# A change to a kernel

A Trainium2 kernel in Tile. Each change is traced through the code before it is run; then its result is given, and at the end why.

## The inputs

From the reference program:

~~~python
D_MODEL = 2048
BATCH = 1
SEQ = 256
DEPTH = 2
CHUNK = 64
Q_BLOCK = 128
N_MIXERS = 2
CONV_WIDTH = 31
N_HEADS = 16
QK_NOPE_DIM = 128
QK_ROPE_DIM = 64
V_HEAD_DIM = 128
Q_LORA_RANK = 512
KV_LORA_RANK = 512
D_FF = 4 * D_MODEL
ROPE_THETA = 10000.0
NORM_EPS = 1e-6
LN_EPS = 1e-5
N_CONV_LAYERS = (DEPTH + 1) // 2
N_MLA_LAYERS = DEPTH // 2
kernel_name = "hybrid_conformer_conv_mla_sqrelu_trunk"
_drawn_inputs = setup_inputs
def setup_inputs(seed: int = 0) -> dict:
    key = jax.random.key(seed)
    ks = iter(jax.random.split(key, 32))
    f32 = jnp.float32
    def dense(shape, fan_in):
        return jax.random.normal(next(ks), shape, f32) * (fan_in ** -0.5)
    def gain(shape):
        return 1.0 + 0.02 * jax.random.normal(next(ks), shape, f32)
    def bias(shape):
        return 0.02 * jax.random.normal(next(ks), shape, f32)
    Nc, Nm, D = N_CONV_LAYERS, N_MLA_LAYERS, D_MODEL
    x = jax.random.normal(next(ks), (BATCH, SEQ, D), f32)
    positions = jnp.broadcast_to(jnp.arange(SEQ, dtype=jnp.int32)[None, :], (BATCH, SEQ))
    return {
        "x": x,
        "positions": positions,
        "norm_mixer_g": gain((DEPTH, D)),
        "norm_mlp_g": gain((DEPTH, D)),
        "conv_w_pw1": dense((Nc, D, 2 * D), D),
        "conv_b_pw1": bias((Nc, 2 * D)),
        "conv_w_dw": dense((Nc, CONV_WIDTH, D), CONV_WIDTH),
        "conv_b_dw": bias((Nc, D)),
        "conv_ln_g": gain((Nc, D)),
        "conv_ln_b": bias((Nc, D)),
        "conv_w_pw2": dense((Nc, D, D), D),
        "conv_b_pw2": bias((Nc, D)),
        "mla_w_in": dense((Nm, D, Q_LORA_RANK + KV_LORA_RANK + QK_ROPE_DIM), D),
        "mla_q_norm_g": gain((Nm, Q_LORA_RANK)),
        "mla_kv_norm_g": gain((Nm, KV_LORA_RANK)),
        "mla_w_q_up": dense((Nm, Q_LORA_RANK, N_HEADS * (QK_NOPE_DIM + QK_ROPE_DIM)), Q_LORA_RANK),
        "mla_w_kv_up": dense((Nm, KV_LORA_RANK, N_HEADS * (QK_NOPE_DIM + V_HEAD_DIM)), KV_LORA_RANK),
        "mla_w_o": dense((Nm, N_HEADS * V_HEAD_DIM, D), N_HEADS * V_HEAD_DIM),
        "mlp_w1": dense((DEPTH, D, D_FF), D),
        "mlp_w2": dense((DEPTH, D_FF, D), D_FF),
        "final_norm_g": gain((D,)),
    }
def setup_inputs(seed=0):
    import zlib
    import numpy as np
    out = dict(_drawn_inputs(seed))
    spreads = {}
    factors = {'norm_mixer_g': 4.019,
     'conv_b_pw1': 4.105,
     'conv_ln_g': 3.94,
     'conv_ln_b': 4.626,
     'conv_b_pw2': 2.671,
     'mla_q_norm_g': 8.0,
     'mla_kv_norm_g': 8.0,
     'final_norm_g': 2.905}
    for name, (base, spread) in spreads.items():
        noise = np.random.default_rng([zlib.crc32(name.encode()), seed]).standard_normal(out[name].shape)
        drawn = base * np.exp(spread * noise) if base else spread * noise
        out[name] = __import__('jax').numpy.asarray(drawn.astype(out[name].dtype))
    for name, factor in factors.items():
        out[name] = (out[name] * factor).astype(out[name].dtype)
    return out
~~~

## The kernel

This version passes the check below. Parts that the changes do not touch are left out, as marked.

~~~python
import math
from contextlib import ExitStack
from fractions import Fraction
import concourse.bass as bass
import concourse.tile as tile
from concourse import mybir
from concourse._compat import with_exitstack
from concourse.masks import make_identity
F32 = mybir.dt.float32
F32R = mybir.dt.float32r
BF16 = mybir.dt.bfloat16
I32 = mybir.dt.int32
AF = mybir.ActivationFunctionType
ALU = mybir.AluOpType
AX = mybir.AxisListType
P = 128
D = 2048
KC = D // P
T = 2
S = T * P
FF = 4 * D
NB = 512
NNB = D // NB
W = 31
PAD = W - 1
H = 16
DN = 128
DR = 64
DV = 128
QR = 512
KR = 512
CHUNK = 64
HALVES = 2
PAD_CONST = 24
PAD_SMALL = 32
PAD_RIGHT = 48
PAD_KV = 8
PAD_O = 56
WB = 6
LOOK = WB // 2 - 1
PE_TAPS = (3, 3, 3, 3)
PE_MORE = (3, 16)
LEAD = 4
REST = (16, 12)
N_WARM = 14
N_WARM_LN = (8, 26, 14)
EPS = 1e-6
LN_EPS = 1e-5
SCALE = (DN + DR) ** -0.5
NEG = -1.0e30
TWO_PI = 2.0 * math.pi
def two_pi_parts(n, bits=6):
    rest = Fraction("6.283185307179586476925286766559005768394338798750")
    parts, lsb = [], Fraction(1, 8)
    for _ in range(n):
        q = (rest // lsb) * lsb
        parts.append(float(q))
        rest -= q
        lsb /= 1 << bits
    return parts
PI_PARTS = two_pi_parts(9)
# ... lines 62 to 88 left out
):
    nc = tc.nc
    PSUM = bass.MemoryType.PSUM
    const = ctx.enter_context(tc.tile_pool(name="const", bufs=1))
    main = ctx.enter_context(tc.tile_pool(name="main", bufs=1))
    wpool = ctx.enter_context(tc.tile_pool(name="wpool", bufs=2))
    small = ctx.enter_context(tc.tile_pool(name="small", bufs=2))
    psum, psum_cx = {}, [ExitStack()]
    def repool(name, **banks):
        psum_cx[0].close()
        psum_cx[0] = ExitStack()
        for kind, n in banks.items():
            psum[kind] = psum_cx[0].enter_context(tc.tile_pool(name=kind + name, bufs=n, space=PSUM, reuse_waits="tile"))
    ctx.callback(lambda: psum_cx[0].close())
    const.tile([P, PAD_CONST], F32, name="pad_const")
    small.tile([P, PAD_SMALL], F32, tag="pad_small", name="pad_small", bufs=1)
    edge = ctx.enter_context(tc.tile_pool(name="edge", bufs=1, side="right"))
    pad_right = edge.tile([P, PAD_RIGHT], F32, name="pad_right")
    nc.gpsimd.memset(pad_right, 0.0)
    uid = [0]
    def nm(s):
        uid[0] += 1
        return f"{s}_{uid[0]}"
    def acc_tile():
        return psum["acc"].tile([P, NB], F32, tag="acc", name=nm("acc"))
    def tr_tile():
        return psum["tr"].tile([P, NB], F32, tag="tr", name=nm("tr"))
    def load(srcs, nj):
        raw = wpool.tile([P, nj, sum(src.shape[-1] for src in srcs)], F32, tag="raw", name=nm("raw"), bufs=3)
        at = 0
        for src in srcs:
            nc.sync.dma_start(raw[:, :, at : at + src.shape[-1]], src)
            at += src.shape[-1]
        return raw
    def split_half(raw, h, eng):
        _, nj, cols = raw.shape
        js = slice(h * nj // 2, (h + 1) * nj // 2)
        hi = wpool.tile([P, nj // 2, cols], F32R, tag="hi", name=nm("hi"), bufs=WB)
        lo = wpool.tile([P, nj // 2, cols], F32R, tag="lo", name=nm("lo"), bufs=WB)
        nc.scalar.activation(hi, raw[:, js, :], AF.Copy)
        eng.tensor_tensor(lo, raw[:, js, :], hi.bitcast(F32), op=ALU.subtract)
        return hi, lo
    def split(raw, eng):
        half = raw.shape[1] // 2
        parts = [split_half(raw, h, eng) for h in range(2)]
        def at_j(j):
            hi, lo = parts[j // half]
            return hi[:, j % half, :], lo[:, j % half, :]
        return at_j
    def load_split(srcs, nj):
        return split(load(srcs, nj), nc.vector)
    def rows(w, k0, nk, c0, n):
        return w[k0 * P : (k0 + nk) * P, c0 : c0 + n].rearrange(
            "(j p) n -> p j n", p=P
        )
    def mm3(ps, sh, sl, mh, ml, start, stop):
        nc.tensor.matmul(ps, sh, mh, start=start, stop=False)
        nc.tensor.matmul(ps, sl, mh, start=False, stop=False)
        nc.tensor.matmul(ps, sh, ml, start=False, stop=stop)
    def hi_part(ps, hi, scale=1.0):
        nc.scalar.activation(hi, ps, AF.Copy, scale=scale)
    def lo_part(ps, hi, lo, scale=None):
        if scale is None:
            nc.vector.tensor_tensor(lo, ps, hi.bitcast(F32), op=ALU.subtract)
        else:
            nc.vector.scalar_tensor_tensor(
                out=lo, in0=ps, scalar=scale, in1=hi.bitcast(F32), op0=ALU.mult, op1=ALU.subtract
            )
    def rsqrt(ms, n, eps, name):
        v = small.tile([P, n], F32, tag=f"v{name}", name=nm("v"))
        y = small.tile([P, n], F32, tag=f"y{name}", name=nm("y"))
        t = small.tile([P, n], F32, tag=f"t{name}", name=nm("t"))
        nc.vector.tensor_scalar(v, ms, scalar1=eps, scalar2=None, op0=ALU.add)
        nc.scalar.activation(t, v, AF.Sqrt)
        nc.vector.reciprocal(y, t)
        nc.vector.tensor_tensor(t, y, y, op=ALU.mult)
        nc.vector.tensor_tensor(t, t, v, op=ALU.mult)
        nc.vector.tensor_scalar(t, t, scalar1=-0.5, scalar2=1.5, op0=ALU.mult, op1=ALU.add)
        nc.vector.tensor_tensor(y, y, t, op=ALU.mult)
        return y
    def warm(fn):
        w = small.tile([P, 1], F32, tag="warm", name=nm("warm"))
        nc.scalar.activation(w, ident[:, 0:1], fn)
    def keep_warm(src, n):
        pt = acc_tile()
        for i in range(n):
            nc.tensor.transpose(pt[:, i % 4 * P : (i % 4 + 1) * P], src, ident)
    def rms_rstd(ssq, n_parts, dim, name):
        ms = small.tile([P, T], F32, tag=f"ms{name}", name=nm("ms"))
        if n_parts > 1:
            nc.vector.tensor_reduce(ms, ssq, axis=AX.X, op=ALU.add)
            nc.vector.tensor_scalar(ms, ms, scalar1=1.0 / dim, scalar2=None, op0=ALU.mult)
        else:
            nc.vector.tensor_scalar(ms, ssq[:, :, 0], scalar1=1.0 / dim, scalar2=None, op0=ALU.mult)
        return rsqrt(ms, T, EPS, name)
    def to_T(src, k0, hi, lo, gain, pt=None):
        pt = pt if pt is not None else tr_tile()
        for j in range(2):
            for t in range(T):
                nc.tensor.transpose(
                    pt[:, j * S + t * P : j * S + (t + 1) * P],
                    src[:, t, (k0 + j) * P : (k0 + j + 1) * P],
                    ident,
                )
        ps = [pt[:, j * S : (j + 1) * S] for j in range(2)]
        for j in range(2):
            hi_part(ps[j], hi(k0 + j), gain[:, k0 + j : k0 + j + 1])
        for j in range(2):
            lo_part(ps[j], hi(k0 + j), lo(k0 + j), gain[:, k0 + j : k0 + j + 1])
    repool("c", acc=4, tr=2, sum=2)
    xs = main.tile([P, T, D], F32, name="xs")
# ... lines 200 to 207 left out
    ident = const.tile([P, P], F32, name="ident")
    make_identity(nc, ident)
    def stage_rows(pool, srcs, queue):
        stage = pool.tile([P, P], F32, tag="stage", name=nm("stage"), bufs=6)
        at = 0
        for v, r in srcs:
            queue.dma_start(stage[at : at + r, :], v.rearrange("a (c p) -> (a c) p", p=P))
            at += r
        return stage
    def turn(dst, stage):
        n = dst.shape[-1]
        pt = tr_tile()
        nc.tensor.transpose(pt[:, :n], stage[:n, :], ident[:n, :n])
        nc.vector.tensor_copy(dst, pt[:, :n])
    n_vecs, n_vecs2 = (sum(r for _, r in v) for v in (vec_rows, vec_rows2))
    vecs = const.tile([P, n_vecs], F32, name="vecs")
    vecs2 = const.tile([P, n_vecs2], F32, name="vecs2")
# ... lines 225 to 229 left out
    def right_pool(name, bufs):
        xt_cx[0].close()
        xt_cx[0] = ExitStack()
        return xt_cx[0].enter_context(tc.tile_pool(name=name, bufs=bufs, side="right", reuse_waits="tile"))
    ctx.callback(lambda: xt_cx[0].close())
    def open_xt(name):
        pool = right_pool(name, 1)
        xt[:] = [
            pool.tile([P, KC // NNB, 2 * S], F32R, name=nm("xt")) for _ in range(NNB)
        ]
# ... lines 240 to 243 left out
    scratch = main.tile([P, NB], F32, name="scratch")
    xh_kt = lambda k, t: xh(k)[:, t * P : (t + 1) * P]
    xl_kt = lambda k, t: xl(k)[:, t * P : (t + 1) * P]
    def residual_stage(last, gain, r_scale=None):
        ssq = small.tile([P, T, NNB], F32, tag="ssq", name=nm("ssq")) if last else None
        def add(n, ps, t):
            sl = slice(n * NB, (n + 1) * NB)
            if r_scale is None:
                nc.vector.tensor_tensor(xs[:, t, sl], ps[t], xs[:, t, sl], op=ALU.add)
            else:
                nc.vector.scalar_tensor_tensor(
                    out=xs[:, t, sl], in0=ps[t], scalar=r_scale[:, t : t + 1], in1=xs[:, t, sl],
                    op0=ALU.mult, op1=ALU.add,
                )
        def prepare(n, only=None):
            sl = slice(n * NB, (n + 1) * NB)
            if last:
                if gain is not None:
                    for j in range(2):
                        to_T(xs, 4 * n + 2 * j, xh, xl, gain)
                for t in range(T) if only is None else [only]:
                    nc.scalar.activation(scratch, xs[:, t, sl], AF.Square, accum_out=ssq[:, t, n : n + 1])
        return ssq, add, prepare
    def product_A(w, k_lo, nk, hi, lo, add, prepare, blocks=range(NNB), due=(), finish=None, before=None):
        due = list(due)
        for n in blocks:
            ps = [acc_tile() for _ in range(T)]
            n_end = 3 if finish is not None and n == blocks[-1] else 0
            wjs = []
            def products(u, t):
                for j in range(4):
                    k = 4 * u + j
                    mm3(ps[t], hi(k, t), lo(k, t), *wjs[u](j), k == 0, k == nk - 1)
            for u in range(nk // 4):
                wjs.append(load_split([rows(w, k_lo + 4 * u, 4, n * NB, NB)], 4))
                if u < nk // 4 - n_end:
                    for j in range(4):
                        k = 4 * u + j
                        for t in range(T):
                            mm3(ps[t], hi(k, t), lo(k, t), *wjs[u](j), k == 0, k == nk - 1)
                while due:
                    prepare(due.pop(0))
                if u == 0 and n_end:
                    before()
            if n_end:
                for t in range(T):
# ... lines 290 to 293 left out
                    finish(t)
            else:
                for t in range(T):
                    add(n, ps, t)
                due.append(n)
        while due:
            prepare(due.pop(0))
    def mlp(layer, ssq, next_gain, finish=None, before=None):
        with ExitStack() as cx:
            mp = cx.enter_context(tc.tile_pool(name=f"mp{layer}", bufs=1, reuse_waits="tile"))
            nkh = FF // P // HALVES
            r2 = small.tile([P, T], F32, tag="r2", name=nm("r2"))
            nssq = None
            for hf in range(HALVES):
                hh, hl = [], []
                for g in range(nkh // 4):
                    ps = [acc_tile() for _ in range(4)]
# ... lines 311 to 320 left out
                    gh = mp.tile([P, 4, S], F32R, tag="gh", name=nm("gh"), bufs=nkh // 4)
                    gl = mp.tile([P, 4, S], F32R, tag="gl", name=nm("gl"), bufs=nkh // 4)
                    for b2 in range(2):
                        v = mp.tile([P, 2, S], F32, tag="v", name=nm("v"), bufs=2)
                        for b in range(2):
                            o = ps[2 * b2 + b]
                            nc.scalar.activation(v[:, b, :], o[:, S:], AF.Copy)
                            nc.vector.tensor_tensor(v[:, b, :], o[:, :S], v[:, b, :], op=ALU.add)
                        nc.vector.scalar_tensor_tensor(out=v, in0=v, scalar=0.0, in1=v, op0=ALU.max, op1=ALU.mult)
                        bs = slice(2 * b2, 2 * b2 + 2)
                        nc.scalar.activation(gh[:, bs, :], v, AF.Copy)
                        nc.vector.tensor_tensor(gl[:, bs, :], v, gh[:, bs, :].bitcast(F32), op=ALU.subtract)
                    hh.append(gh)
                    hl.append(gl)
                if hf == 0:
                    r = rms_rstd(ssq, NNB, D, "n")
                    nc.vector.tensor_tensor(r2, r, r, op=ALU.mult)
                nssq, add, prepare = residual_stage(hf == HALVES - 1, next_gain, r2)
                product_A(
                    mlp_w2[layer],
                    hf * nkh,
                    nkh,
                    lambda k, t: hh[k // 4][:, k % 4, t * P : (t + 1) * P],
                    lambda k, t: hl[k // 4][:, k % 4, t * P : (t + 1) * P],
                    add,
                    prepare,
                    finish=(lambda t: finish(nssq, t)) if finish is not None and hf == HALVES - 1 else None,
                    before=lambda: before(nssq),
                )
            return nssq
    with ExitStack() as cx:
        cv = cx.enter_context(tc.tile_pool(name="cv", bufs=1, reuse_waits="tile"))
        cv2 = cx.enter_context(tc.tile_pool(name="cv2", bufs=2, reuse_waits="tile"))
# ... lines 354 to 357 left out
        NW = W * KC // 4
        w_dw = const.tile([P, W * KC], F32, name="w_dw")
        vecs_rows = stage_rows(cv, vec_rows, nc.scalar)
        xn = cv.tile([P, T, D], F32, tag="tok", name="xn")
        b2 = cv.tile([P, D], F32, name="b2")
        cn = cv.tile([P, T, D], F32, tag="tok", name="cn")
        sh = cv.tile([P, KC, S], F32R, name="sh")
        sl_ = cv.tile([P, KC, S], F32R, name="sl_")
        stats = cv.tile([P, T, KC // 2, 6], F32, name="stats")
        UC = 2
        NU = UC * KC
        raws, wjs = {}, {}
        def conv_load(n):
            if n < NU:
                c, k = n // UC, n % UC * 8
                raws[n] = load(
                    [rows(conv_w_pw1[0], k, 8, c * P, P), rows(conv_w_pw1[0], k, 8, D + c * P, P)], 8
                )
            elif n < NU + KC // 2:
                raws[n] = load([rows(conv_w_pw2[0], 2 * (n - NU), 2, 0, 2 * NB)], 2)
        def conv_half(n, h):
            if n < NU + KC // 2:
                wjs[n, h] = split_half(raws[n], h, nc.gpsimd if 0 < n + h and n < NU + 2 else nc.vector)
        def conv_split(n):
            conv_half(n, 0)
            conv_half(n, 1)
        def conv_w(n, j):
            half = raws[n].shape[1] // 2
            hi, lo = wjs[n, j // half]
            return hi[:, j % half, :], lo[:, j % half, :]
        def conv_mm(c, k0, nk=4):
            for k in range(k0, k0 + nk):
                wh, wl = conv_w(UC * c + k // 8, k % 8)
                for b in range(2):
                    bs = slice(b * P, (b + 1) * P)
                    o = pss[c][b][:, :S]
                    nc.tensor.matmul(o, wh[:, bs], xh(k), start=k == 0, stop=False)
                    nc.tensor.matmul(o, wh[:, bs], xl(k), start=False, stop=False)
                    nc.tensor.matmul(o, wl[:, bs], xh(k), start=False, stop=k == KC - 1)
        pss, ubs, pcs, cas, cts = {}, {}, {}, {}, {}
        n_pe = lambda c: 0 if c == 0 else PE_TAPS[c % 4] + {KC - 2: PE_MORE[0], KC - 1: PE_MORE[1]}.get(c, 0)
        rest = lambda c: {KC - 2: REST[1], KC - 1: 0}.get(c, REST[0])
        tap = lambda c, w: w_dw[:, w * KC + c : w * KC + c + 1]
        def sum_tile():
            return psum["sum"].tile([P, NB], F32, tag="sum", name=nm("sum"))
        def glu(c):
            ub = ubs[c] = cv2.tile([P, PAD + S], F32, tag="ub", name=nm("ub"), bufs=3)
            nc.gpsimd.memset(ub[:, 0:PAD], 0.0)
            sg = cv2.tile([P, S], F32, tag="sg", name=nm("sg"))
            va, ga = pss.pop(c)
            nc.scalar.activation(sg, ga[:, :S], AF.Sigmoid, bias=b_pw1[:, KC + c : KC + c + 1])
            nc.vector.scalar_tensor_tensor(
                out=ub[:, PAD:], in0=va[:, :S], scalar=b_pw1[:, c : c + 1], in1=sg, op0=ALU.add, op1=ALU.mult
            )
        def diag(c, w):
            dg = cv2.tile([P, P], F32, tag="dg", name=nm("dg"), bufs=16)
            nc.scalar.activation(dg, ident, AF.Copy, scale=tap(c, w))
            return dg
        def pe_taps(c, dgs):
            pc = pcs[c] = sum_tile()[:, :S]
            for w in range(n_pe(c)):
                if w == len(dgs):
                    dgs.append(diag(c, w))
                nc.tensor.matmul(pc, dgs[w], ubs[c][:, w : w + S], start=w == 0, stop=w == n_pe(c) - 1)
            left[c] = list(range(n_pe(c), W))
            if 0 < c < KC - 1:
                nc.scalar.activation(pc, pc, AF.Identity, bias=b_dw[:, c : c + 1])
            elif c:
                pcs[c], last_sum[:] = acc_tile()[:, :S], [pc]
        left, last_sum = {}, []
        def ca_part(c):
            if c // 2 not in cas:
                cas[c // 2] = cv2.tile([P, 2, S], F32, tag="ca", name=nm("ca"))
            return cas[c // 2][:, c % 2, :]
        def dve_tap(c):
            w = left[c].pop(0)
            out = pcs[c]
            if c in (0, KC - 1) and w == n_pe(c):
# ... lines 436 to 438 left out
                )
                return
            if c == KC - 1:
                if not left[c]:
                    half = cv2.tile([P, S], F32, tag="half", name=nm("half"), bufs=1)
# ... lines 444 to 446 left out
                    nc.vector.tensor_tensor(ca_part(c), last_sum[0], half, op=ALU.add)
                    return
            elif not left[c]:
                out = ca_part(c)
# ... lines 451 to 453 left out
        def dve_taps(c, rest, fill):
            n = 0
            while len(left[c]) > rest or left.get(c - 1):
                if left.get(c - 1):
                    dve_tap(c - 1)
                if n < LEAD and c < KC - 1 and left.get(c - 1):
                    if fill:
                        fill.pop(0)()
                elif len(left[c]) > rest:
                    dve_tap(c)
                n += 1
            while fill:
                fill.pop(0)()
        def to_tokens(c):
            if c % 2 == 0:
                cts[c // 2] = tr_tile()
            ct = cts[c // 2]
            for t in range(T):
                q = 2 * t + c % 2
                nc.tensor.transpose(
                    ct[:, q * P : (q + 1) * P], cas[c // 2][:, c % 2, t * P : (t + 1) * P], ident
                )
        def ln_stats(c):
            fill = []
            if c % 2 == 1:
                ct = cts.pop(c // 2)
                for t in range(T):
                    fill.append(
                        lambda t=t: nc.vector.bn_stats(stats[:, t, c // 2, :], ct[:, t * S : (t + 1) * S])
                    )
                fill.append(lambda: nc.scalar.activation(
                    cn[:, :, (c - 1) * P : (c + 1) * P], ct.rearrange("p (t n) -> p t n", t=T), AF.Copy
                ))
            return fill
        conv_load(0)
        conv_load(1)
        w_rows = []
        for i in range(4):
            w_rows.append(cv.tile([P, P], F32, tag="stage", name=nm("stage"), bufs=6))
# ... lines 493 to 497 left out
        with tc.manual_schedule():
            warm(AF.Sqrt)
            xst = cv.tile([P, NNB, 6], F32, name="xst")
            xsq = cv.tile([P, 2], F32, name="xsq")
            xmv = cv.tile([P, 2], F32, name="xmv")
            ms0 = cv.tile([P, T], F32, name="ms0")
            for h in range(2):
                hs = slice(h * D // 2, (h + 1) * D // 2)
                nc.scalar.activation(xn[:, 1, hs], xs[:, 1, hs], AF.Square, accum_out=xsq[:, h : h + 1])
            for n in range(NNB):
                nc.vector.bn_stats(xst[:, n, :], xs[:, 0, n * NB : (n + 1) * NB])
# ... lines 509 to 517 left out
            def norm0(n):
                for t in range(T):
                    nc.vector.tensor_scalar(
                        xn[:, t, n * NB : (n + 1) * NB], xs[:, t, n * NB : (n + 1) * NB],
                        scalar1=r0[:, t : t + 1], scalar2=None, op0=ALU.mult,
                    )
            def turn0(n):
                for j in range(2):
                    pt = acc_tile() if n == 2 else sum_tile() if n == 1 else None
                    to_T(xn, 4 * n + 2 * j, xh, xl, g_mix[0], pt)
            for n in range(NNB):
# ... lines 529 to 550 left out
            for c in range(1, KC + 1):
                n = UC * c
                conv_load(n + 3)
                glu(c - 1)
                fills += ln_stats(c - 4) if c > 3 else []
                fill, fills = fills[: 1 + c % 2], fills[1 + c % 2 :]
                if c < KC:
# ... lines 558 to 574 left out
                if 2 <= c < 2 + T * NNB:
                    t, i = divmod(c - 2, NNB)
                    sl = slice(i * NB, (i + 1) * NB)
                    nc.gpsimd.tensor_tensor(xs[:, t, sl], xs[:, t, sl], b2[:, sl], op=ALU.add)
            warm(AF.Sqrt)
            keep_warm(ident, N_WARM_LN[0])
# ... lines 581 to 587 left out
            mv = small.tile([P, T, 2], F32, tag="mv", name=nm("mv"))
# ... lines 589 to 594 left out
            def ln_norm(jj):
                ks = slice(2 * jj * P, (2 * jj + 2) * P)
                for t in range(T):
                    nc.vector.tensor_scalar(
                        cn[:, t, ks], cn[:, t, ks], scalar1=mv[:, t, 0:1], scalar2=rl[:, t : t + 1],
                        op0=ALU.subtract, op1=ALU.mult,
                    )
            def ln_swish(jj):
# ... lines 603 to 616 left out
                ks = slice(2 * jj, 2 * jj + 2)
                nc.scalar.activation(sh[:, ks, :], sp, AF.Copy)
                nc.vector.tensor_tensor(sl_[:, ks, :], sp, sh[:, ks, :].bitcast(F32), op=ALU.subtract)
            sh_kt = lambda k, t: sh[:, k, t * P : (t + 1) * P]
            sl_kt = lambda k, t: sl_[:, k, t * P : (t + 1) * P]
            NP = KC // 2
            for jj in range(3):
# ... lines 624 to 641 left out
        ssq, add, prepare = residual_stage(True, g_mlp[0])
# ... lines 643 to 646 left out
    HR = DR // 2
    with tc.tile_pool(name="rt", bufs=1, reuse_waits="tile") as rt:
        pos_i = rt.tile([P, T], I32, name="pos_i")
        nc.scalar.dma_start(pos_i, positions[0].rearrange("(t p) -> p t", p=P))
        pos = rt.tile([P, T], F32, name="pos")
        nc.vector.tensor_copy(pos, pos_i)
        fr = rt.tile([P, HR], F32, name="fr")
        nc.scalar.dma_start(fr, inv_freq[0:1, :].partition_broadcast(P))
        an = rt.tile([P, T, HR], F32, name="an")
        for t in range(T):
            nc.vector.tensor_scalar(an[:, t, :], fr, scalar1=pos[:, t : t + 1], scalar2=None, op0=ALU.mult)
        MAGIC = 1.5 * 2.0**23
        BIG = 2048.0
        k1 = rt.tile([P, T, HR], F32, name="k1")
        k2 = rt.tile([P, T, HR], F32, name="k2")
        an2 = rt.tile([P, T, HR], F32, name="an2")
        def turns(dst, src, unit):
            nc.vector.tensor_scalar(
                dst, src, scalar1=1.0 / (TWO_PI * unit), scalar2=MAGIC, op0=ALU.mult, op1=ALU.add
            )
            nc.vector.tensor_scalar(dst, dst, scalar1=MAGIC, scalar2=unit, op0=ALU.subtract, op1=ALU.mult)
        def off(dst, src, k, i):
            nc.vector.scalar_tensor_tensor(
                out=dst, in0=k, scalar=-PI_PARTS[i], in1=src, op0=ALU.mult, op1=ALU.add
            )
        turns(k1, an, BIG)
# ... lines 673 to 686 left out
        off(an, an, k2, 4)
        off(an, an, k1, 8)
        nc.vector.tensor_scalar(
            an, an, scalar1=3.1415925, scalar2=-3.1415925, op0=ALU.min, op1=ALU.max
        )
        sin = const.tile([P, T, HR], F32, name="sin")
        cos = const.tile([P, T, HR], F32, name="cos")
        nc.scalar.activation(sin, an, AF.Sin)
        nc.scalar.activation(an2, an, AF.Abs)
        nc.vector.tensor_scalar(an2, an2, scalar1=-1.0, scalar2=math.pi / 2, op0=ALU.mult, op1=ALU.add)
        nc.scalar.activation(cos, an2, AF.Sin)
    ssq = mlp(0, ssq, g_mix[1])
    with ExitStack() as cx:
        at = cx.enter_context(tc.tile_pool(name="at", bufs=1, reuse_waits="tile"))
        at2 = cx.enter_context(tc.tile_pool(name="at2", bufs=2, reuse_waits="tile"))
        def rope(dst, src, t, nh):
            a, b = src[:, :, 0:HR], src[:, :, HR:DR]
            cb = cos[:, t : t + 1, :].broadcast_to([P, nh, HR])
            sb = sin[:, t : t + 1, :].broadcast_to([P, nh, HR])
            m = [at2.tile([P, 4, HR], F32, tag=f"m{i}", name=nm("m"), bufs=1)[:, :nh, :] for i in range(4)]
            nc.vector.tensor_tensor(m[0], a, cb, op=ALU.mult)
            nc.vector.tensor_tensor(m[1], b, sb, op=ALU.mult)
            nc.vector.tensor_tensor(m[2], b, cb, op=ALU.mult)
            nc.vector.tensor_tensor(m[3], a, sb, op=ALU.mult)
            nc.vector.tensor_tensor(dst[:, :, 0:HR], m[0], m[1], op=ALU.subtract)
            nc.vector.tensor_tensor(dst[:, :, HR:DR], m[2], m[3], op=ALU.add)
        HG = 4
        NG = H // HG
        DQ = DN + DR
        NKV = (KR + DR) // 2
        NJ = 4
        wq4 = mla_w_q_up[0].rearrange("(j p) (h n) -> p j h n", p=P, n=DQ)
        units, pieces = [], {}
        def unit(key, srcs, shape):
            pieces[key] = len(units)
            units.append((srcs, shape))
        for u in range(KC // 2):
            unit(("kv", u), [rows(mla_w_in[0], 2 * u, 2, QR, 2 * NKV)], [P, 2, 2 * NKV])
        for u in range(KC // 4):
            unit(("q", u), [rows(mla_w_in[0], 4 * u, 4, 0, QR)], [P, 4, QR])
        def kv_unit(g, i):
            unit(("kvu", g, i), [rows(mla_w_kv_up[0], 0, NJ, (g * HG + 2 * i) * (DN + DV), 2 * (DN + DV))],
                 [P, NJ, 2 * (DN + DV)])
        def q_units(g):
            hs = slice(g * HG, (g + 1) * HG)
            unit(("qn", g), [wq4[:, j : j + 1, hs, :DN] for j in range(NJ)], [P, NJ, HG * DN])
            unit(("qp", g), [wq4[:, j : j + 1, hs, DN:] for j in range(NJ)], [P, NJ, HG * DR])
        for g in range(NG):
            if g == 0:
                kv_unit(g, 0)
                kv_unit(g, 1)
                q_units(g)
            else:
                q_units(g)
                kv_unit(g, 0)
                kv_unit(g, 1)
        for m in range(H // 2):
            unit(("o", m), [rows(mla_w_o[0], 2 * m, 2, 0, 2 * NB)], [P, 2, 2 * NB])
        raws, parts = {}, {}
        def u_load(n):
            if n < len(units):
                srcs, shape = units[n]
                raw = raws[n] = wpool.tile(shape, F32, tag="raw", name=nm("raw"), bufs=3)
                for i, src in enumerate(srcs):
                    dst = raw if len(srcs) == 1 else raw[:, i : i + 1, :]
                    if len(src.shape) == 4:
                        dst = dst.rearrange("p j (h n) -> p j h n", h=src.shape[2])
                    nc.sync.dma_start(dst, src)
        def u_split(n, h):
            if n < len(units):
                parts[n, h] = split_half(raws[n], h, nc.vector)
        def w_at(key, j):
            n = pieces[key]
            half = units[n][1][1] // 2
            hi, lo = parts[n, j // half]
            return hi[:, j % half, :], lo[:, j % half, :]
        def start_unit(key, h):
            n = pieces[key]
            pending.append((n + LOOK, h))
        pending = []
        def prefetch(n=9):
            while pending and n > 0:
                n -= 1
                u, h = pending.pop(0)
                u_split(u, h)
                if h == 1:
                    u_load(u + 3)
        pad_kv = at.tile([P, PAD_KV], F32, name="pad_kv")
        nc.gpsimd.memset(pad_kv, 0.0)
        kvh = at.tile([P, KR // P, S], F32R, name="kvh")
        kvl = at.tile([P, KR // P, S], F32R, name="kvl")
        qh = at.tile([P, QR // P, S], F32R, name="qh")
        ql = at.tile([P, QR // P, S], F32R, name="ql")
        kpA = at.tile([P, S], F32R, name="kpA")
        kpB = at.tile([P, S], F32R, name="kpB")
        qpB = [at.tile([P, HG, S], F32R, name=f"qpB{i}") for i in range(2)]
        mk, mq = scratch[:, :S], scratch[:, S:]
        for m in (mk, mq):
            nc.vector.memset(m[DR:, :], 0.0)
        for t in range(T):
            row = slice(DR + t * (P - DR) // 2, DR + t * (P - DR) // 2 + 1)
            nc.vector.memset(mk[row, (t + 1) * P - CHUNK : (t + 1) * P], NEG)
            nc.vector.memset(mq[row, t * P : t * P + CHUNK], 1.0)
        nc.scalar.activation(kpB[DR:, :], mk[DR:, :], AF.Copy)
        for i in range(2):
            for j in range(HG):
                nc.scalar.activation(qpB[i][DR:, j, :], mq[DR:, :], AF.Copy)
        pad_o = at.tile([P, PAD_O], F32, name="pad_o")
        nc.gpsimd.memset(pad_o, 0.0)
        oh = at.tile([P, H, S], F32R, name="oh")
        ol = at.tile([P, H, S], F32R, name="ol")
        kvh_k, kvl_k, qh_k, ql_k = (lambda k, a=a: a[:, k, :] for a in (kvh, kvl, qh, ql))
        def squares(src, dim):
            sq = small.tile([P, T, 1], F32, tag="sq", name=nm("sq"))
            for t in range(T):
                nc.scalar.activation(scratch, src[:, t, :dim], AF.Square, accum_out=sq[:, t, :])
            return sq
        def normed(src, dim, sq):
            rr = rms_rstd(sq, 1, dim, "m")
            for t in range(T):
                nc.vector.tensor_scalar(
                    src[:, t, :dim], src[:, t, :dim], scalar1=rr[:, t : t + 1], scalar2=None, op0=ALU.mult
                )
        gp = []
        kTs, vvs, qTs, qps, qpAs = {}, {}, {}, {}, {}
        def parts_tile(tag):
            return [gp[0].tile([P, HG, S], F32R, tag=tag + c, name=nm(tag + c)) for c in "hl"]
        def in_parts(o, parts, i):
            hi_part(o, parts[0][:, i, :])
            lo_part(o, parts[0][:, i, :], parts[1][:, i, :])
        def kv_piece(g, i, c):
            key = ("kvu", g, i)
            if i == 0 and c == 0:
                kTs[g] = parts_tile("kT")
                vvs[g] = gp[0].tile([P, T, HG * DV], F32, tag="vv", name=nm("vv"))
            if c < 2:
                start_unit(key, c)
            po = acc_tile()
            if c < 2:
                o = po[:, :S]
                ns = slice(c * (DN + DV), c * (DN + DV) + DN)
                for j in range(NJ):
                    wh, wl = w_at(key, j)
                    nc.tensor.matmul(o, wh[:, ns], kvh[:, j, :], start=j == 0, stop=False)
                    nc.tensor.matmul(o, wh[:, ns], kvl[:, j, :], start=False, stop=False)
                    nc.tensor.matmul(o, wl[:, ns], kvh[:, j, :], start=False, stop=j == NJ - 1)
                in_parts(o, kTs[g], 2 * i + c)
            else:
                t = c - 2
                ts = slice(t * P, (t + 1) * P)
                o = po[:, : 2 * DV].rearrange("p (h n) -> p h n", h=2)
                for j in range(NJ):
                    wh, wl = (a.rearrange("p (h n) -> p h n", h=2)[:, :, DN:] for a in w_at(key, j))
                    mm3(o, kvh[:, j, ts], kvl[:, j, ts], wh, wl, j == 0, j == NJ - 1)
                nc.vector.tensor_copy(vvs[g][:, t, 2 * i * DV : 2 * (i + 1) * DV], po[:, : 2 * DV])
        def qn_piece(g, i):
            key = ("qn", g)
            if i == 0:
                qTs[g] = parts_tile("qT")
            if i < 2:
                start_unit(key, i)
            o = acc_tile()[:, :S]
            ns = slice(i * DN, (i + 1) * DN)
            for j in range(NJ):
                wh, wl = w_at(key, j)
                nc.tensor.matmul(o, wh[:, ns], qh[:, j, :], start=j == 0, stop=False)
                nc.tensor.matmul(o, wh[:, ns], ql[:, j, :], start=False, stop=False)
                nc.tensor.matmul(o, wl[:, ns], qh[:, j, :], start=False, stop=j == NJ - 1)
            in_parts(o, qTs[g], i)
        def qp_piece(g, t):
            key = ("qp", g)
            start_unit(key, t)
            o = acc_tile()[:, : HG * DR]
            ts = slice(t * P, (t + 1) * P)
            for j in range(NJ):
                wh, wl = w_at(key, j)
                mm3(o, qh[:, j, ts], ql[:, j, ts], wh, wl, j == 0, j == NJ - 1)
            qp = at2.tile([P, HG, DR], F32, tag="qp", name=nm("qp"))
            rope(qp, o.rearrange("p (h n) -> p h n", h=HG), t, HG)
            hl = qps[g, t] = at2.tile([P, HG, 2, DR], F32R, tag="qhl", name=nm("qhl"))
            hi_part(qp, hl[:, :, 0, :])
            lo_part(qp, hl[:, :, 0, :], hl[:, :, 1, :])
        def qp_turn(g, m):
            pt = tr_tile()
            for i in range(2):
                for t in range(T):
                    nc.tensor.transpose(
                        pt[:, i * S + t * P : i * S + (t + 1) * P],
                        qps[g, t][:, 2 * m + i, :, :].rearrange("p a b -> p (a b)").bitcast(F32),
                        ident,
                    )
            if m == 0:
                qpAs[g] = gp[0].tile([P, HG, S], F32R, tag="qpA", name=nm("qpA"))
            hs = slice(2 * m, 2 * m + 2)
            o = pt.rearrange("p (i n) -> p i n", i=2)
            nc.scalar.activation(qpAs[g][:, hs, :], o, AF.Copy)
            nc.scalar.activation(qpB[g % 2][:DR, hs, :], o[:DR], AF.Copy)
        def kv_work(g):
            return [lambda i=i, c=c: kv_piece(g, i, c) for i in range(HG // 2) for c in range(4)]
        def q_work(g):
            return [lambda i=i: qn_piece(g, i) for i in range(HG)] + [lambda t=t: qp_piece(g, t) for t in range(T)]
        def group_work(g):
            kv = kv_work(g)
            return q_work(g) + kv
        sides = [(0, 0, P), (1, P, S)]
        scs, prs, zss, pTs = {}, {}, {}, {}
        def scores(h):
            g, i = divmod(h, HG)
            ss = scs[h] = acc_tile()
            mx = at2.tile([P, T], F32, tag="mx", name=nm("mx"))
            zs = zss[h] = at2.tile([P, T], F32, tag="zs", name=nm("zs"))
            pr = prs[h] = at2.tile([P, 3 * P], F32, tag="pr", name=nm("pr"))
            for t, at_, n in sides:
                o = ss[:, at_ : at_ + n]
                ts = slice(t * P, (t + 1) * P)
                qT, kT = ([a[:, i, :] for a in x] for x in (qTs[g], kTs[g]))
                mm3(o, qT[0][:, ts], qT[1][:, ts], kT[0][:, :n], kT[1][:, :n], True, False)
                nc.tensor.matmul(o, qpAs[g][:, i, ts], kpA[:, :n], start=False, stop=False)
                nc.tensor.matmul(o, qpB[g % 2][:, i, ts], kpB[:, :n], start=False, stop=True)
            for t, at_, n in sides:
                nc.vector.tensor_reduce(mx[:, t : t + 1], ss[:, at_ : at_ + n], axis=AX.X, op=ALU.max)
            nc.vector.tensor_scalar(mx, mx, scalar1=-SCALE, scalar2=None, op0=ALU.mult)
            for t, at_, n in sides:
                nc.scalar.activation(
                    pr[:, at_ : at_ + n], ss[:, at_ : at_ + n], AF.Exp, bias=mx[:, t : t + 1], scale=SCALE,
                    accum_out=zs[:, t : t + 1],
                )
        def weights(h):
            pr, zs = prs[h], zss.pop(h)
            nc.vector.reciprocal(zs, zs)
            for t, at_, n in sides:
                q = pr[:, at_ : at_ + n]
                nc.vector.tensor_scalar(q, q, scalar1=zs[:, t : t + 1], scalar2=None, op0=ALU.mult)
        def weights_turn(h):
            pr = prs.pop(h)
            pt = tr_tile()
            for b in range(3):
                nc.tensor.transpose(pt[:, b * P : (b + 1) * P], pr[:, b * P : (b + 1) * P], ident)
            pT = pTs[h] = gp[0].tile([P, 3 * P], F32, tag="pT", name=nm("pT"))
            nc.scalar.activation(pT, pt[:, : 3 * P], AF.Copy)
        def values(h):
            g, i = divmod(h, HG)
            pT = pTs.pop(h)
            vs = slice(i * DV, (i + 1) * DV)
            o = acc_tile()[:, :S]
            nc.tensor.matmul(o, vvs[g][:, 0, vs], pT[:, :S], start=True, stop=False)
            nc.tensor.matmul(o[:, P:], vvs[g][:, 1, vs], pT[:, S:], start=False, stop=True)
            hi_part(o, oh[:, h, :])
            lo_part(o, oh[:, h, :], ol[:, h, :])
        oh_kt = lambda k, t: oh[:, k, t * P : (t + 1) * P]
        ol_kt = lambda k, t: ol[:, k, t * P : (t + 1) * P]
        ps_o = []
        def o_piece(k):
            m, j = divmod(k, 2)
            if k == 0:
                ps_o.extend([[acc_tile() for _ in range(T)] for _ in range(2)])
            start_unit(("o", m), j)
            wh, wl = w_at(("o", m), j)
            for b in range(2):
                bs = slice(b * NB, (b + 1) * NB)
                for t in range(T):
                    mm3(ps_o[b][t], oh_kt(k, t), ol_kt(k, t), wh[:, bs], wl[:, bs], k == 0, k == H - 1)
        with tc.manual_schedule():
# ... lines 950 to 955 left out
            ckv = at.tile([P, T, KR + DR], F32, tag="cx", name="ckv")
# ... lines 957 to 968 left out
            for t in range(T):
                for i in range(2):
                    nc.scalar.activation(
                        ckv[:, t, i * NKV : (i + 1) * NKV], ps[t][i][:, :NKV], AF.Copy, scale=r[:, t : t + 1]
                    )
            ps = [acc_tile() for _ in range(T)]
            for k in range(KC):
                u, j = divmod(k, 4)
                if j in (0, 2):
                    start_unit(("q", u), j // 2)
                    prefetch()
                wh, wl = w_at(("q", u), j)
                for t in range(T):
                    mm3(ps[t], xh_kt(k, t), xl_kt(k, t), wh, wl, k == 0, k == KC - 1)
                if k == 0:
                    sq = squares(ckv, KR)
                if k == 3:
                    normed(ckv, KR, sq)
                    kps = []
                    for t in range(T):
                        kp = at2.tile([P, 1, DR], F32, tag="kp", name=nm("kp"))
                        rope(kp, ckv[:, t : t + 1, KR:], t, 1)
                        hhl = at2.tile([P, 3, DR], F32R, tag="hhl", name=nm("hhl"))
                        for i in range(2):
                            hi_part(kp[:, 0, :], hhl[:, i, :])
                        lo_part(kp[:, 0, :], hhl[:, 0, :], hhl[:, 2, :])
                        kps.append(hhl.rearrange("p a b -> p (a b)").bitcast(F32))
                if k == 9:
                    to_T(ckv, 0, kvh_k, kvl_k, g_kv)
                if k == 11:
                    to_T(ckv, 2, kvh_k, kvl_k, g_kv)
                if k == 13:
                    pt = tr_tile()
                    for t in range(T):
                        nc.tensor.transpose(pt[:, t * P : (t + 1) * P], kps[t][:, : 2 * DR], ident)
                        nc.tensor.transpose(pt[:DR, S + t * P : S + (t + 1) * P], kps[t][:, 2 * DR :], ident)
                    nc.scalar.activation(kpA, pt[:, :S], AF.Copy)
                    nc.scalar.activation(kpB[:DR, :], pt[:DR, S:], AF.Copy)
            cq = at.tile([P, T, QR], F32, tag="cx", name="cq")
            for t in range(T):
                nc.scalar.activation(cq[:, t, :], ps[t], AF.Copy, scale=r[:, t : t + 1])
            sq = squares(cq, QR)
            gp.append(right_pool("gp", 2))
            work = kv_work(0)
            for w in work[:2]:
                w()
                prefetch()
            normed(cq, QR, sq)
            for w in work[2:6]:
                w()
                prefetch()
            to_T(cq, 0, qh_k, ql_k, g_q)
            to_T(cq, 2, qh_k, ql_k, g_q)
            for w in work[6:] + q_work(0):
                w()
                prefetch()
            work = group_work(1)
            warm(AF.Exp)
            work[0]()
            for m in range(2):
                qp_turn(0, m)
            for w in work[1:3]:
                prefetch(1)
                w()
            work = work[3:]
            for g in range(NG):
                for i in range(HG):
                    h = g * HG + i
                    n = -(-len(work) // (HG - i))
                    todo, work = work[:n], work[n:]
                    scores(h)
                    todo.pop(0)()
                    if h > 0:
                        weights_turn(h - 1)
                    if i > 1 and g + 1 < NG:
                        qp_turn(g + 1, i - 2)
                    if h > 1:
                        values(h - 2)
                    weights(h)
                    prefetch(1)
                    for w in todo:
                        w()
                        prefetch(1)
                if g + 2 < NG:
                    work = group_work(g + 2)
                elif g + 2 == NG:
                    work = [lambda k=k: o_piece(k) for k in range(H - HG)]
            weights_turn(H - 1)
            values(H - 2)
            for k in (H - 4, H - 3):
                o_piece(k)
            values(H - 1)
            for k in (H - 2, H - 1):
                o_piece(k)
            prefetch()
        open_xt("xt1")
        ssq, add, prepare = residual_stage(True, g_mlp[1])
# ... lines 1066 to 1069 left out
    with tc.tile_pool(name="fin", bufs=1, reuse_waits="tile") as fp:
        gf = fp.tile([P, D], F32, name="gf")
        nc.scalar.dma_start(gf, final_norm_g.rearrange("(a n) -> a n", a=1).partition_broadcast(P))
        def gained(t, n):
            sl = slice(n * NB, (n + 1) * NB)
            nc.vector.tensor_tensor(xs[:, t, sl], xs[:, t, sl], gf[:, sl], op=ALU.mult)
        def finish(ssq, t):
            n = NNB - 1
            sl = slice(n * NB, (n + 1) * NB)
            v = small.tile([P, 1], F32, tag="msf", name=nm("ms"))
            w = small.tile([P, 1], F32, tag="wsf", name=nm("ws"))
            y = small.tile([P, 1], F32, tag="ysf", name=nm("ys"))
            q = small.tile([P, 1], F32, tag="qsf", name=nm("qs"))
# ... lines 1083 to 1088 left out
            for n in range(NNB):
# ... lines 1090 to 1094 left out
                elif n:
                    nc.scalar.activation(ob, ob, AF.Copy, scale=y)
                else:
                    nc.vector.tensor_scalar(ob, ob, scalar1=y, scalar2=None, op0=ALU.mult)
                nc.sync.dma_start(out[0, t * P : (t + 1) * P, n * NB : (n + 1) * NB], ob)
        part = []
        def before(ssq):
            for t in range(T):
                m = small.tile([P, 1], F32, tag="msp", name=nm("msp"))
                nc.vector.tensor_reduce(m, ssq[:, t, : NNB - 1], axis=AX.X, op=ALU.add)
                nc.vector.tensor_scalar(m, m, scalar1=1.0 / D, scalar2=EPS, op0=ALU.mult, op1=ALU.add)
                part.append(m)
                for n in range(NNB - 1):
                    gained(t, n)
        mlp(1, ssq, None, finish, before)
_INS = [
# ... lines 1111 to 1114 left out
def kernel(**inputs):
# ... lines 1116 to 1120 left out
    given = {name: np.ascontiguousarray(inputs[name]) for name in _INS}
    given["inv_freq"] = (10000.0 ** (-np.arange(0, DR, 2, dtype=np.float64) / DR)).astype(np.float32)[None, :]
    for name, a in given.items():
        arrays[f"in_{name}"] = a
        args.append(nc.dram_tensor(f"in_{name}", a.shape, mybir.dt.from_np(a.dtype), kind="ExternalInput").ap())
    args.append(nc.dram_tensor("out_0", (1, S, D), F32, kind="ExternalOutput").ap())
    with tile.TileContext(nc) as tc:
        trunk_kernel(tc, *args)
    r = run_bass_kernel_spmd(nc, [arrays], core_ids=[0])
    return r.results[0]["out_0"]
~~~

## The check

Each version is built for the chip and then run in the instruction-level simulator with its race detector on. The run must end, and the outputs must be finite and agree with the reference within bounds. A version can fail by a data race, a semaphore race, a deadlock, NaN or inf, wrong values, a read of memory that it has not written, or a refusal by the build. The simulator fills memory that was never written with NaN and refuses most reads of bytes that still belong to an earlier tile. Tile gives a tile its slot at its first write; tiles of one tag take their slots in the order in which the code first writes them, while other ready work may be reordered; a deadlock over slots is found when the kernel is built. The race detector takes semaphore waits and drains, with what follows from them, as order. Queue order serves between TensorE's matmuls and transposes, except in the row-tile case below; on another engine it does not order a compute instruction's write after an earlier compute instruction's read, whatever the distance. It also counts as data races, when nothing orders them, two engines on one PSUM bank and 32-partition quadrant, reads included; two matmuls from different row tiles of one tiling mode into one bank and quadrant; and two Pool instructions in which different Q7 cores both read or both write the same 16 partitions, the cores being counted from each operand's start partition. A wait on an engine's compute instruction covers its earlier compute instructions. Most reads of SBUF or PSUM bytes last written under another tensor's name are refused, padding included.

## Change 1, to the kernel above

~~~diff
--- before.py
+++ after.py
@@ -699,17 +699,17 @@
     with ExitStack() as cx:
         at = cx.enter_context(tc.tile_pool(name="at", bufs=1, reuse_waits="tile"))
         at2 = cx.enter_context(tc.tile_pool(name="at2", bufs=2, reuse_waits="tile"))
-        def rope(dst, src, t, nh):
+        def rope(dst, src, t, nh, eng):
             a, b = src[:, :, 0:HR], src[:, :, HR:DR]
             cb = cos[:, t : t + 1, :].broadcast_to([P, nh, HR])
             sb = sin[:, t : t + 1, :].broadcast_to([P, nh, HR])
             m = [at2.tile([P, 4, HR], F32, tag=f"m{i}", name=nm("m"), bufs=1)[:, :nh, :] for i in range(4)]
-            nc.vector.tensor_tensor(m[0], a, cb, op=ALU.mult)
-            nc.vector.tensor_tensor(m[1], b, sb, op=ALU.mult)
-            nc.vector.tensor_tensor(m[2], b, cb, op=ALU.mult)
-            nc.vector.tensor_tensor(m[3], a, sb, op=ALU.mult)
-            nc.vector.tensor_tensor(dst[:, :, 0:HR], m[0], m[1], op=ALU.subtract)
-            nc.vector.tensor_tensor(dst[:, :, HR:DR], m[2], m[3], op=ALU.add)
+            eng.tensor_tensor(m[0], a, cb, op=ALU.mult)
+            eng.tensor_tensor(m[1], b, sb, op=ALU.mult)
+            eng.tensor_tensor(m[2], b, cb, op=ALU.mult)
+            eng.tensor_tensor(m[3], a, sb, op=ALU.mult)
+            eng.tensor_tensor(dst[:, :, 0:HR], m[0], m[1], op=ALU.subtract)
+            eng.tensor_tensor(dst[:, :, HR:DR], m[2], m[3], op=ALU.add)
         HG = 4
         NG = H // HG
         DQ = DN + DR
@@ -729,8 +729,10 @@
                  [P, NJ, 2 * (DN + DV)])
         def q_units(g):
             hs = slice(g * HG, (g + 1) * HG)
-            unit(("qn", g), [wq4[:, j : j + 1, hs, :DN] for j in range(NJ)], [P, NJ, HG * DN])
-            unit(("qp", g), [wq4[:, j : j + 1, hs, DN:] for j in range(NJ)], [P, NJ, HG * DR])
+            qn = ("qn", g), [wq4[:, j : j + 1, hs, :DN] for j in range(NJ)], [P, NJ, HG * DN]
+            qp = ("qp", g), [wq4[:, j : j + 1, hs, DN:] for j in range(NJ)], [P, NJ, HG * DR]
+            for u in (qn, qp) if g else (qp, qn):
+                unit(*u)
         for g in range(NG):
             if g == 0:
                 kv_unit(g, 0)
@@ -861,11 +863,22 @@
             for j in range(NJ):
                 wh, wl = w_at(key, j)
                 mm3(o, qh[:, j, ts], ql[:, j, ts], wh, wl, j == 0, j == NJ - 1)
-            qp = at2.tile([P, HG, DR], F32, tag="qp", name=nm("qp"))
-            rope(qp, o.rearrange("p (h n) -> p h n", h=HG), t, HG)
+            qr = at2.tile([P, HG, DR], F32, tag="qr", name=nm("qr"), bufs=1)
+            nc.scalar.activation(qr, o.rearrange("p (h n) -> p h n", h=HG), AF.Copy)
+            qp = at2.tile([P, HG, DR], F32, tag="qp", name=nm("qp"), bufs=1)
+            rope(qp, qr, t, HG, nc.gpsimd)
             hl = qps[g, t] = at2.tile([P, HG, 2, DR], F32R, tag="qhl", name=nm("qhl"))
+            later.append(lambda: qp_parts(qp, hl))
+        later = []
+        def piece(work):
+            due = list(later)
+            del later[:]
+            work()
+            for fn in due:
+                fn()
+        def qp_parts(qp, hl):
             hi_part(qp, hl[:, :, 0, :])
-            lo_part(qp, hl[:, :, 0, :], hl[:, :, 1, :])
+            nc.gpsimd.tensor_tensor(hl[:, :, 1, :], qp, hl[:, :, 0, :].bitcast(F32), op=ALU.subtract)
         def qp_turn(g, m):
             pt = tr_tile()
             for i in range(2):
@@ -884,7 +897,9 @@
         def kv_work(g):
             return [lambda i=i, c=c: kv_piece(g, i, c) for i in range(HG // 2) for c in range(4)]
         def q_work(g):
-            return [lambda i=i: qn_piece(g, i) for i in range(HG)] + [lambda t=t: qp_piece(g, t) for t in range(T)]
+            qn = [lambda i=i: qn_piece(g, i) for i in range(HG)]
+            qp = [lambda t=t: qp_piece(g, t) for t in range(T)]
+            return qn + qp if g else qp + qn
         def group_work(g):
             kv = kv_work(g)
             return q_work(g) + kv
@@ -987,7 +1002,7 @@
                     kps = []
                     for t in range(T):
                         kp = at2.tile([P, 1, DR], F32, tag="kp", name=nm("kp"))
-                        rope(kp, ckv[:, t : t + 1, KR:], t, 1)
+                        rope(kp, ckv[:, t : t + 1, KR:], t, 1, nc.vector)
                         hhl = at2.tile([P, 3, DR], F32R, tag="hhl", name=nm("hhl"))
                         for i in range(2):
                             hi_part(kp[:, 0, :], hhl[:, i, :])
@@ -1020,16 +1035,15 @@
             to_T(cq, 0, qh_k, ql_k, g_q)
             to_T(cq, 2, qh_k, ql_k, g_q)
             for w in work[6:] + q_work(0):
-                w()
+                piece(w)
                 prefetch()
             work = group_work(1)
             warm(AF.Exp)
-            work[0]()
             for m in range(2):
                 qp_turn(0, m)
-            for w in work[1:3]:
+            for w in work[:3]:
                 prefetch(1)
-                w()
+                piece(w)
             work = work[3:]
             for g in range(NG):
                 for i in range(HG):
@@ -1037,7 +1051,7 @@
                     n = -(-len(work) // (HG - i))
                     todo, work = work[:n], work[n:]
                     scores(h)
-                    todo.pop(0)()
+                    piece(todo.pop(0))
                     if h > 0:
                         weights_turn(h - 1)
                     if i > 1 and g + 1 < NG:
@@ -1047,7 +1061,7 @@
                     weights(h)
                     prefetch(1)
                     for w in todo:
-                        w()
+                        piece(w)
                         prefetch(1)
                 if g + 2 < NG:
                     work = group_work(g + 2)
~~~

### Trace

1. The diff, hunk by hunk.
   - `rope` takes `eng`. Its six `tensor_tensor` touch tags `m0` to `m3` (one slot each), `cos`, `sin`, `src` and `dst`.
   - `q_units` swaps the unit order for g = 0 to qp, then qn. This touches `units`, `pieces` and tags `raw`, `hi`, `lo`.
   - `qp_piece` copies PSUM to a new tile `qr` (one slot). `qp` goes from the pool default of two slots to `bufs=1`, rope moves to Pool, and the split moves into `later`.
   - New `piece` and `qp_parts`. The low part is a Pool subtract into `qhl`.
   - `q_work` puts qp first for g = 0.
   - The `kp` call of rope passes `nc.vector`.
   - The start of the head loop: `work[0]()` moves behind `qp_turn`, and calls go through `piece`.
   - Two calls inside the head loop go through `piece`.

2. Are the Pool operands legal? Before the change, rope read `o`, an accumulator in PSUM. Now `nc.scalar.activation(qr, o.rearrange(...), AF.Copy)` moves it first. `a` and `b` are slices of `qr` in SBUF; `cb` and `sb` are broadcasts of const tiles; `m[i]`, `qp` and `hl` are SBUF tiles. The Trainium skill's PSUM page bars GpSimd from PSUM, and no Pool operand lies there. All operands start at partition 0 and have 128 partitions, so each Q7 core reads and writes its own 16 partitions in every one of these instructions. The F32R output of a Pool subtract already occurs in `split_half` with `nc.gpsimd`. Legal.

3. Are the new bytes written before they are read? `qr` [P, 4, 64] is written whole by the Copy. rope writes `dst[:, :, 0:32]` and `dst[:, :, 32:64]`, all of `qp`. `qp_parts` writes `hl[:, :, 0, :]` and `hl[:, :, 1, :]`, all of `qhl`. The lambda closes over the `qp` and `hl` of its own call of `qp_piece`, so t = 0 and t = 1 keep separate names. Late binding does no harm here.

4. Space. `qr` adds 4 * 64 * 4 = 1024 bytes in one slot, and `qp` loses one slot of 1024 bytes. The net is zero.

5. Do units and pieces still agree for g = 0? Units run kvu(0,0), kvu(0,1), qp(0), qn(0). Work runs kv pieces, qp t = 0 and 1, qn 0 to 3. `start_unit(("qp", 0), t)` appends (n + 2, 0) and (n + 2, 1). `qn_piece` then appends (n + 3, 0) and (n + 3, 1), with n the index of qp. The pending order stays ascending. Each split of unit u + 2 needs the `hi` and `lo` halves of unit u - 1, whose readers are emitted by then, with six slots holding three units. For `raw`, `u_split(u, 1)` still precedes `u_load(u + 3)`. For the move of `work[0]`: `prefetch(9)` has emptied `pending`, so the first `prefetch(1)` does nothing. The h = 0 entry of `qn_piece(1, 0)` is split before work[1], as before. Consistent.

6. Is `qhl` complete before `qp_turn`? For g = 0, the due of t = 1 is emitted after `qn_piece(0, 0)`, long before `qp_turn(0, 0)`. For g = 1, three items are already taken, 11 remain, and head 0 takes three: qn 3, qp 0, qp 1. The due of t = 1 follows the first kv piece in head 1, and `qp_turn(1, 0)` comes in head 2. For g = 2, 14 items remain and n = 4: head 4 takes qn 0 to 3, head 5 takes qp 0, qp 1 and two kv pieces, and `qp_turn(2, 0)` comes in head 6. No missing writer.

7. Do `qr` and `m0` to `m3` have a slot at each use? `qr` of t = 0 has its last reader `m[3]` inside the same call, so the Copy of t = 1 waits on Pool work already queued ahead. The `m` tiles likewise end at the two closing ops of their own rope. Both make progress.

8. Does `qp`, with one slot, have one when t = 1 writes? Running `piece` by hand for g = 0:
   - `piece(qp 0)`: `due` = []. The Copy writes qr0, rope on Pool writes qp0, and `later` = [parts0].
   - `piece(qp 1)`: `due` = [parts0], `later` cleared, then `work()` runs first. It emits the Copy into qr1 and Pool rope, whose fifth op is `eng.tensor_tensor(dst[:, :, 0:HR], m[0], m[1], ...)`, the first write of qp1.
   - Only after `work()` does `for fn in due: fn()` emit parts0: ScalarE reads qp0 in `hi_part(qp, hl[:, :, 0, :])`, and Pool reads qp0 in the subtract.
   
   The single slot of tag `qp` belongs to qp0 until every access to qp0 is done. The fifth rope op of qp1 therefore needs the Pool subtract of parts0, which stands behind it on the same Pool queue.

9. Could that subtract overtake? Tile may reorder other ready work where it is free to, and parts0 is ready once rope 0 is done. This code, however, stands inside `with tc.manual_schedule():`, opened before `ckv` and still open through the head loop. The printed `raw` discipline (split, then load three ahead) is written for emission order there. Keeping that order puts qp1's write ahead of its own release on an in-order queue. An allocator filling slots in this order finds none free, with the release still to come.

10. Does another line lend a second slot? `tag="qp"` occurs only at this tile, now with `bufs=1`; the pool's `bufs=2` no longer applies. `reuse_waits="tile"` concerns waits for reuse and adds no slot. The same pattern returns in head 0, where piece(qp 0) and piece(qp 1) of group 1 are adjacent. Tag `qhl` has two slots: hl1 is first written in parts1, after parts0, so it holds no cycle.

11. Weighing. Operands, unit order, space and initialisation close. What remains is the cycle on tag `qp`: qp1 waits for parts0, and parts0 is queued behind qp1. It is met at the first pair of qp pieces of group 0, and a cycle over slots is found at build. The doubt is only whether the manual schedule would let parts0 go earlier. The forecast is a deadlock over the single `qp` slot.

Verdict before the run: it deadlocks (chance of passing: 10 in 100).

### Result

The version deadlocked.

~~~text
DeadlockException: Deadlock detected!
Tile qp_1407_10022 (needed by I-10031, InstTensorTensor from kernel.py::711) is waiting for a slot of tag 'qp' of pool 'at2' (bufs=1); all of that tag's slots are held by qp_1397_9991.
Tile raw_1424_10084 (needed by I-10085, InstDMACopy from kernel.py::756) is waiting for a slot of tag 'raw' of pool 'wpool' (bufs=3); all of that tag's slots are held by raw_1377_9843, raw_1390_9928, raw_1415_10040.
If the tiles on a line above must be live at the same time, raise bufs= for their tag or give some of them another tag.
  line 1141, in kernel: with tile.TileContext(nc) as tc:
~~~

## Trying a fix

Step 8 found it: qp_1407 at I-10031 is the second group-0 qp, and qp_1397 holds the one slot. raw_1424 is a consequence, its releasing splits queued behind the second qp's deferred copy. Two live qp are needed; rotating in place pays for them with qr's slot.

~~~diff
--- before.py
+++ after.py
@@ -864,8 +864,7 @@
                 wh, wl = w_at(key, j)
                 mm3(o, qh[:, j, ts], ql[:, j, ts], wh, wl, j == 0, j == NJ - 1)
-            qr = at2.tile([P, HG, DR], F32, tag="qr", name=nm("qr"), bufs=1)
-            nc.scalar.activation(qr, o.rearrange("p (h n) -> p h n", h=HG), AF.Copy)
-            qp = at2.tile([P, HG, DR], F32, tag="qp", name=nm("qp"), bufs=1)
-            rope(qp, qr, t, HG, nc.gpsimd)
+            qp = at2.tile([P, HG, DR], F32, tag="qp", name=nm("qp"))
+            nc.scalar.activation(qp, o.rearrange("p (h n) -> p h n", h=HG), AF.Copy)
+            rope(qp, qp, t, HG, nc.gpsimd)
             hl = qps[g, t] = at2.tile([P, HG, 2, DR], F32R, tag="qhl", name=nm("qhl"))
             later.append(lambda: qp_parts(qp, hl))
~~~

The second qp takes its own slot, so its rope no longer waits for the deferred subtract. A third comes only after both splits are emitted. Two slots of 1024 bytes equal the total before the change. The new risk is rope in place, but m0 to m3 take all four products before either half of dst is written, and Tile tracks that write after read. The raw wait should vanish too; a hidden later fault remains possible. Chance of passing: 88 in 100.

The patched version passed the check.

The run confirms that two `qp` slots holding the copy in place end the deadlock, and that the `raw` wait went with it; the patched version was not run on a chip. The patch cures the fault. It keeps the Pool rope and the deferral, and gives up the separate `qr` tile. Running `due` before `work()` in `piece` would be another place to mend, at the cost of the deferral.

## Why change 1 failed

By the check's text a tile takes its slot at its first write, and by the message qp_1397 still held the only slot at that write. Its last reads include the Pool subtract of parts0, which stands behind that write on the same Pool queue, so the write waits for a release that its own queue holds back. Before the change tag `qp` had the pool's two slots, and `hi_part` and `lo_part` read each `qp` inside the call that wrote it.

On a chip. The build stops while the instructions are being ordered, so no program exists and nothing reaches a chip.

The trace in hindsight. The forecast was right, by the right cause. Step 8 decided it. The result settles the doubt left in step 9, which rested on a reading of `manual_schedule`: the deferred Pool subtract was not moved ahead of the write. It also bears out step 10, that no other line lends `qp` a second slot. The trace did not foresee the blocked `raw` tile, which was downstream: the patched version passed with no edit to `raw`.

To carry over. When a tile's last reads are deferred past the next tile's first write under a manual schedule, and one of them stands behind that write on its queue or depends on something that does, count both tiles as live and compare the count for the tag with `bufs`.
